# A change to a kernel

A Trainium2 kernel in Tile for eight cores. Each change is traced through the code before it is run; then its result is given, and at the end why.

## The reference

~~~python
import jax, jax.numpy as jnp
from jax import lax
import numpy as np
D_MODEL = 2048
BATCH = 1
SEQ = 512
DEPTH = 1
DEC_BATCH = 1
DEC_SEQ = 256
PAST_LEN = 128
MIX_WIDTH = D_MODEL
F_WIDTH = MIX_WIDTH // 2
F_GROUPS = 8
F_CH = F_WIDTH // F_GROUPS
A_WIDTH = MIX_WIDTH - F_WIDTH
HEAD_DIM = 64
N_Q_HEADS = A_WIDTH // HEAD_DIM
N_KV_HEADS = 4
GQA_GROUP = N_Q_HEADS // N_KV_HEADS
KV_WIDTH = N_KV_HEADS * HEAD_DIM
IN_WIDTH = F_WIDTH + A_WIDTH + 2 * KV_WIDTH
WINDOW = 128
BLOCK = 128
ROPE_THETA = 10000.0
D_FF = 4 * D_MODEL
EPS = 1e-6
NEG_INF = -1e30
kernel_name = "hymba_fnet_swa_encoder"
def rmsnorm(x, g):
    xf = x.astype(jnp.float32)
    y = xf * lax.rsqrt(jnp.mean(xf * xf, axis=-1, keepdims=True) + EPS)
    return (y * g.astype(jnp.float32)).astype(x.dtype)
def rope_tables(seq_len):
    inv_freq = 1.0 / (ROPE_THETA ** (jnp.arange(0, HEAD_DIM, 2, dtype=jnp.float32) / HEAD_DIM))
    pos = jnp.arange(seq_len, dtype=jnp.float32)
    ang = pos[:, None] * inv_freq[None, :]
    ang = jnp.concatenate([ang, ang], axis=-1)
    return jnp.cos(ang), jnp.sin(ang)
def apply_rope(x, cos, sin):
    half = HEAD_DIM // 2
    x1, x2 = x[..., :half], x[..., half:]
    rot = jnp.concatenate([-x2, x1], axis=-1)
    c = cos[None, :, None, :].astype(x.dtype)
    s = sin[None, :, None, :].astype(x.dtype)
    return x * c + rot * s
def fourier_mix(zf, w_f):
    spec = jnp.fft.fft2(zf.astype(jnp.float32), axes=(1, 3), norm='ortho')
    re = spec.real.astype(zf.dtype)
    return jnp.einsum('bsgc,gcd->bsgd', re, w_f)
def window_attention(q, k, v, sink):
    B, S = q.shape[0], q.shape[1]
    nb = S // BLOCK
    qb = q.reshape(B, nb, BLOCK, N_KV_HEADS, GQA_GROUP, HEAD_DIM)
    pad = ((0, 0), (BLOCK, BLOCK), (0, 0), (0, 0))
    kp = jnp.pad(k, pad).reshape(B, nb + 2, BLOCK, N_KV_HEADS, HEAD_DIM)
    vp = jnp.pad(v, pad).reshape(B, nb + 2, BLOCK, N_KV_HEADS, HEAD_DIM)
    kb = jnp.concatenate([kp[:, :-2], kp[:, 1:-1], kp[:, 2:]], axis=2)
    vb = jnp.concatenate([vp[:, :-2], vp[:, 1:-1], vp[:, 2:]], axis=2)
    scale = HEAD_DIM ** -0.5
    s = jnp.einsum('bnqhgd,bnkhd->bnhgqk', qb, kb).astype(jnp.float32) * scale
    blk = jnp.arange(nb)[:, None] * BLOCK
    qpos = blk + jnp.arange(BLOCK)[None, :]
    kpos = blk - BLOCK + jnp.arange(3 * BLOCK)[None, :]
    valid = (jnp.abs(qpos[:, :, None] - kpos[:, None, :]) <= WINDOW) \
        & (kpos >= 0)[:, None, :] & (kpos < S)[:, None, :]
    s = jnp.where(valid[None, :, None, None, :, :], s, NEG_INF)
    sink_l = sink.astype(jnp.float32).reshape(N_KV_HEADS, GQA_GROUP)[None, None, :, :, None, None]
    m = jnp.maximum(jnp.max(s, axis=-1, keepdims=True), sink_l)
    p = jnp.exp(s - m)
    p = p / (jnp.sum(p, axis=-1, keepdims=True) + jnp.exp(sink_l - m))
    o = jnp.einsum('bnhgqk,bnkhd->bnqhgd', p.astype(v.dtype), vb)
    return o.reshape(B, S, N_Q_HEADS, HEAD_DIM)
def hybrid_layer(x, ln_mix_g, w_in, w_fourier, attn_sink, out_norm_fourier_g,
                 out_norm_attn_g, w_out, ln_mlp_g, w_up, w_down):
    B, S, _ = x.shape
    h = rmsnorm(x, ln_mix_g)
    z = h @ w_in
    o1 = F_WIDTH
    o2 = o1 + A_WIDTH
    o3 = o2 + KV_WIDTH
    zf = z[..., :o1].reshape(B, S, F_GROUPS, F_CH)
    q = z[..., o1:o2].reshape(B, S, N_Q_HEADS, HEAD_DIM)
    k = z[..., o2:o3].reshape(B, S, N_KV_HEADS, HEAD_DIM)
    v = z[..., o3:].reshape(B, S, N_KV_HEADS, HEAD_DIM)
    of = fourier_mix(zf, w_fourier).reshape(B, S, F_WIDTH)
    cos, sin = rope_tables(S)
    q = apply_rope(q, cos, sin)
    k = apply_rope(k, cos, sin)
    oa = window_attention(q, k, v, attn_sink).reshape(B, S, A_WIDTH)
    mixed = jnp.concatenate([rmsnorm(of, out_norm_fourier_g), rmsnorm(oa, out_norm_attn_g)], axis=-1)
    x = x + mixed @ w_out
    h = rmsnorm(x, ln_mlp_g)
    u = jax.nn.relu(h @ w_up)
    x = x + (u * u) @ w_down
    return x
def setup_float32(seed: int = 0) -> dict:
    key = jax.random.key(0)
    ks = jax.random.split(key, 16)
    f32 = jnp.float32
    nrm = lambda k, shape, s: jax.random.normal(k, shape, f32) * s
    return {
        'x_prompt': nrm(ks[0], (BATCH, SEQ, D_MODEL), 1.0),
        'x_sample': nrm(ks[1], (DEC_BATCH, DEC_SEQ, D_MODEL), 1.0),
        'ln_mix_g': 1.0 + nrm(ks[2], (DEPTH, D_MODEL), 0.02),
        'w_in': nrm(ks[3], (DEPTH, D_MODEL, IN_WIDTH), D_MODEL ** -0.5),
        'w_fourier': nrm(ks[4], (DEPTH, F_GROUPS, F_CH, F_CH), F_CH ** -0.5),
        'attn_sink': nrm(ks[5], (DEPTH, N_Q_HEADS), 0.5),
        'out_norm_fourier_g': 1.0 + nrm(ks[6], (DEPTH, F_WIDTH), 0.02),
        'out_norm_attn_g': 1.0 + nrm(ks[7], (DEPTH, A_WIDTH), 0.02),
        'w_out': nrm(ks[8], (DEPTH, MIX_WIDTH, D_MODEL), MIX_WIDTH ** -0.5),
        'ln_mlp_g': 1.0 + nrm(ks[9], (DEPTH, D_MODEL), 0.02),
        'w_up': nrm(ks[10], (DEPTH, D_MODEL, D_FF), D_MODEL ** -0.5),
        'w_down': nrm(ks[11], (DEPTH, D_FF, D_MODEL), D_FF ** -0.5),
        'ln_final_g': 1.0 + nrm(ks[12], (D_MODEL,), 0.02),
    }
def trunk(x, ln_mix_g, w_in, w_fourier, attn_sink, out_norm_fourier_g,
          out_norm_attn_g, w_out, ln_mlp_g, w_up, w_down, ln_final_g):
    for l in range(DEPTH):
        x = hybrid_layer(x, ln_mix_g[l], w_in[l], w_fourier[l], attn_sink[l],
                         out_norm_fourier_g[l], out_norm_attn_g[l], w_out[l],
                         ln_mlp_g[l], w_up[l], w_down[l])
    return rmsnorm(x, ln_final_g)
def reference_float32(x_prompt, x_sample, ln_mix_g, w_in, w_fourier, attn_sink,
              out_norm_fourier_g, out_norm_attn_g, w_out, ln_mlp_g, w_up,
              w_down, ln_final_g):
    y_prompt = trunk(x_prompt, ln_mix_g, w_in, w_fourier, attn_sink, out_norm_fourier_g,
                     out_norm_attn_g, w_out, ln_mlp_g, w_up, w_down, ln_final_g)
    y_sample = trunk(x_sample, ln_mix_g, w_in, w_fourier, attn_sink, out_norm_fourier_g,
                     out_norm_attn_g, w_out, ln_mlp_g, w_up, w_down, ln_final_g)
    return (y_prompt, y_sample)
_drawn_inputs = setup_float32
def setup_float32(seed=0):
    import zlib
    import numpy as np
    out = dict(_drawn_inputs(seed))
    spreads = {}
    factors = {'attn_sink': 8.0,
     'out_norm_fourier_g': 5.141,
     'out_norm_attn_g': 5.351,
     'ln_mlp_g': 3.671,
     'ln_final_g': 2.914}
    for name, (base, spread) in spreads.items():
        noise = np.random.default_rng([zlib.crc32(name.encode()), seed]).standard_normal(out[name].shape)
        drawn = base * np.exp(spread * noise) if base else spread * noise
        out[name] = __import__('jax').numpy.asarray(drawn.astype(out[name].dtype))
    for name, factor in factors.items():
        out[name] = (out[name] * factor).astype(out[name].dtype)
    return out
def setup_inputs():
    return {k: jnp.asarray(v).astype(jnp.bfloat16) for k, v in setup_float32(0).items()}
def reference(**inputs):
    out = reference_float32(**{k: v.astype(jnp.float32) for k, v in inputs.items()})
    return jax.tree.map(lambda v: v.astype(jnp.bfloat16), out)
~~~

## The kernel

This version passes the check below. Lines that stand in the diff are not repeated here, as marked.

~~~python
# ... lines 1 to 3 stand in the diff
from concourse import mybir
BF = mybir.dt.bfloat16
F32 = mybir.dt.float32
ALU = mybir.AluOpType
ACT = mybir.ActivationFunctionType
AX = mybir.AxisListType
D = 2048
EPS = 1e-6
ALL8 = ("core_a", "core_b", "hbm")
def input_shard_spec():
    return {
        "w_up": (None, None, ALL8),
        "w_down": (None, ALL8, None),
        "w_out": (None, None, ALL8),
        "w_fourier": (None, ALL8, None, None),
        "attn_sink": (None, ALL8),
        "out_norm_fourier_g": (None, ALL8),
        "out_norm_attn_g": (None, ALL8),
        "ln_mlp_g": (None, ALL8),
    }
def _tables():
    j = np.arange(512)
    ang = 2.0 * np.pi * (np.outer(j, j) % 512) / 512.0
    cs = np.stack([np.cos(ang), np.sin(ang)])
    cs = cs.reshape(2, 4, 128, 512).transpose(2, 0, 1, 3)
    c = np.arange(128)
    ang = 2.0 * np.pi * (np.outer(c, c) % 128) / 128.0
    cc = np.stack([np.cos(ang), np.sin(ang)], axis=1)
    inv = 1.0 / (10000.0 ** (np.arange(0, 64, 2, dtype=np.float32) / 64))
    a = np.arange(512, dtype=np.float32)[None, :] * np.tile(inv, 4)[:, None].astype(np.float32)
    rope = np.stack([np.cos(a), np.sin(a)], axis=1)
    r = np.zeros((64, 64), np.float32)
    for m in range(32):
        r[m + 32, m] = -1.0
        r[m, m + 32] = 1.0
    rot = np.zeros((128, 128), np.float32)
    rot[:64, :64] = r
    rot[64:, 64:] = r
    kdup = np.zeros((128, 128), np.float32)
    kdup[:64, :64] = np.eye(64)
    kdup[:64, 64:] = np.eye(64)
    krot = np.zeros((128, 128), np.float32)
    krot[:64, :64] = r
    krot[:64, 64:] = r
    ident = np.eye(128)
    i, jj = np.arange(128)[:, None], np.arange(128)[None, :]
    mprev = np.where(jj >= i, 0.0, -1e30)
    mnext = np.where(jj <= i, 0.0, -1e30)
    sel = np.zeros((128, 240))
    for p in range(128):
        sel[p, 112 + p % 16] = 1.0
    small = np.concatenate([ident, rot, kdup, krot, mprev, mnext, cc.reshape(128, 256), sel], axis=1)
    blk = (i % 16 == jj % 16).astype(np.float32)
    b = ml_dtypes.bfloat16
    return cs.reshape(128, -1).astype(b), rope.reshape(128, -1).astype(b), small.astype(b), blk
def kernel(tc, ins, outs):
    nc = tc.nc
    G = [list(range(8))]
    cs_np, rope_np, small_np, blk_np = _tables()
    cs_d = nc.inline_tensor(cs_np, name="t_cs")
    rope_d = nc.inline_tensor(rope_np, name="t_rope")
    small_d = nc.inline_tensor(small_np, name="t_small")
    blk_d = nc.inline_tensor(blk_np, name="t_blk")
    pid = nc.partition_id()
    SEQ = {
# ... lines 69 to 81 stand in the diff
        ident, rot, kdup, krot, mprev, mnext = (small[:, i * 128 : (i + 1) * 128] for i in range(6))
        cc = small[:, 768:1024]
        sel = small[:, 1024:1264]
# ... lines 85 to 100 stand in the diff
            q["xT"] = ctile([128, 16, N], "xT" + k)
            q["mix"] = ctile([128, q["W"]], "mix" + k)
            q["mg"] = ctile([128, 8, q["W"]], "mg" + k)
            q["x1g"] = ctile([128, 2, N], "x1g" + k)
            q["x1"] = ctile([128, 2, N], "x1" + k)
            q["hg"] = ctile([128, 8, 2, N], "hg" + k)
            q["x1n"] = ctile([128, nt, 256], "x1n" + k)
            q["x1f"] = ctile([128, nt, 256], "x1f" + k)
# ... lines 109 to 122 stand in the diff
            sem_i[0] += 1
            inc = cc_ctx.remote_dma_broadcast_einops(dst, src, remote_sem=sem, **kw)
            cc_ctx.wait_inc(sem, inc, acquire=[dst])
        wk = tc.sbuf_pool(name="mid", bufs=2)
        wk = wk.__enter__()
        mid_pool = wk
        def mtile(shape, name, dt=BF):
            return mid_pool.tile(shape, dt, name=name, bufs=1)
        cs = mtile([128, 2, 4, 512], "cs")
        rope = mtile([128, 2, 512], "rope")
        win = mtile([128, 16, 384], "win")
        wf = mtile([128, 128], "wf")
# ... lines 135 to 222 stand in the diff
            nc.vector.tensor_copy(q["mix"][:, 2 * N + slot * nt : 2 * N + (slot + 1) * nt], ps[:, 0:nt])
# ... lines 224 to 290 stand in the diff
                    scs.append(sc)
                negm = st.tile([128, 2], F32, name="negm", tag="negm")
                nc.vector.scalar_tensor_tensor(negm[:], mx[:], -0.125, nsink[:], ALU.mult, ALU.min)
                es_ = st.tile([128, 2], F32, name="es_", tag="es_")
                nc.vector.tensor_tensor(es_[:], negm[:], sinkf[:], ALU.add)
# ... lines 296 to 301 stand in the diff
                nc.vector.reciprocal(rec[:], den[:])
                pt = ptp.tile([128, 8, 128], BF, name="ps_pt", tag="tp")
                nb = nk // 128
                for h in range(2):
                    nc.vector.tensor_scalar(prob[:, h, 0:nk], prob[:, h, 0:nk], rec[:, h : h + 1], None, ALU.mult)
                    for i in range(nb):
# ... lines 308 to 321 stand in the diff
            nc.vector.tensor_reduce(ss[:, 0 : 2 * nt], mg[:, :, 2 * N : 2 * N + 2 * nt].rearrange("p r j -> p j r"), AX.X, ALU.add)
# ... lines 323 to 352 stand in the diff
            pt = ptp.tile([128, 8, 128], BF, name="ps_n", tag="tp")
            for t in range(nt):
                for c in range(2):
                    nc.tensor.transpose(pt[:, 2 * t + c, :], q["x1"][:, c, t * 128 : (t + 1) * 128], ident)
            nc.vector.tensor_copy(q["x1n"][:].rearrange("p t n -> p (t n)"), pt[:, 0 : 2 * nt, :].rearrange("p t n -> p (t n)"))
            bcast(q["x1f"][:], q["x1n"][:], rearrange="R (S t) b n -> S (R t) b n", sizes=dict(S=8))
        def r2calc(k):
            q = SEQ[k]
            nt = q["nt"]
            ss = st.tile([128, 4], F32, name="ss2", tag="ss2")
            for t in range(nt):
                junk = late[0].tile([128, 256], BF, name="junk2", tag="junk2")
                nc.scalar.activation(junk[:], q["x1f"][:, t, :], ACT.Square, accum_out=ss[:, t : t + 1])
            ps = psm.tile([128, 512], F32, name="ps_r2", tag="sm")
            nc.tensor.matmul(ps[:, 0:nt], lhsT=blk[:], rhs=ss[:, 0:nt], start=True, stop=True)
# ... lines 368 to 384 stand in the diff
                ps = pmm.tile([128, 512], F32, name="ps_d", tag="mm")
# ... lines 386 to 396 stand in the diff
            acc = psm.tile([128, 512], F32, name="ps_f", tag="sm")
            for cb in range(8):
                nc.tensor.matmul(acc[:, 0:256], lhsT=sel[:, 112 - 16 * cb : 240 - 16 * cb], rhs=rs[:, cb * 256 : (cb + 1) * 256], start=(cb == 0), stop=(cb == 7))
            y = late[0].tile([128, 256], F32, name="y", tag="y")
            nc.vector.scalar_tensor_tensor(y[:], acc[:, 0:256], q["r2"][:, b : b + 1], q["x1f"][:, b, :], ALU.mult, ALU.add)
# ... lines 402 to 407 stand in the diff
            rstd(r[:], ps[:, 0:1], D, 1)
            o = late[0].tile([128, 256], BF, name="o", tag="o")
            nc.vector.scalar_tensor_tensor(o[:], y[:], r[:], gfin[:], ALU.mult, ALU.mult)
# ... lines 411 to 457 stand in the diff
~~~

## The check

Each version is built for the chip and then run in the instruction-level simulator with its race detector on. The run must end, and the outputs must be finite and agree with the reference within bounds. A version can fail by a data race, a semaphore race, a deadlock, NaN or inf, wrong values, a read of memory that it has not written, or a refusal by the build. The simulator fills memory that was never written with NaN and refuses most reads of bytes that still belong to an earlier tile. Tile gives a tile its slot at its first write; tiles of one tag take their slots in the order in which the code first writes them, while other ready work may be reordered; a deadlock over slots is found when the kernel is built. The race detector takes semaphore waits and drains, with what follows from them, as order. Queue order serves between TensorE's matmuls and transposes, except in the row-tile case below; on another engine it does not order a compute instruction's write after an earlier compute instruction's read, whatever the distance. It also counts as data races, when nothing orders them, two engines on one PSUM bank and 32-partition quadrant, reads included; two matmuls from different row tiles of one tiling mode into one bank and quadrant; and two Pool instructions in which different Q7 cores both read or both write the same 16 partitions, the cores being counted from each operand's start partition. A wait on an engine's compute instruction covers its earlier compute instructions. Most reads of SBUF or PSUM bytes last written under another tensor's name are refused, padding included.

## Change 1, to the kernel above

~~~diff
--- before.py
+++ after.py
@@ -1,3 +1,5 @@
+import itertools
+import contextlib
 import ml_dtypes
 import numpy as np
 import concourse.bass as bass
@@ -69,13 +71,13 @@
         "S": dict(x=ins["x_sample"], N=256, nt=2, out=outs[1], dft=1.0 / np.sqrt(256.0 * 128.0)),
         "P": dict(x=ins["x_prompt"], N=512, nt=4, out=outs[0], dft=1.0 / 256.0),
     }
-    import contextlib
     with contextlib.ExitStack() as es:
         cp = es.enter_context(tc.sbuf_pool(name="const", bufs=1))
         st = es.enter_context(tc.sbuf_pool(name="stat", bufs=4))
         ptp = es.enter_context(tc.psum_pool(name="ptp", bufs=2))
-        pmm = es.enter_context(tc.psum_pool(name="pmm", bufs=4))
+        pmm = es.enter_context(tc.psum_pool(name="pmm", bufs=3))
         psm = es.enter_context(tc.psum_pool(name="psm", bufs=2))
+        pop = es.enter_context(tc.psum_pool(name="pop", bufs=1))
         def ctile(shape, name, dt=BF):
             return cp.tile(shape, dt, name=name)
         small = ctile([128, small_np.shape[1]], "small")
@@ -85,16 +87,15 @@
         blk = ctile([128, 128], "blk", F32)
         wout = ctile([128, 16, 256], "wout")
         wup = ctile([128, 16, 1024], "wup")
-        g_in = ctile([128, 16], "g_in")
-        g_inf = ctile([128, 16], "g_inf", F32)
-        g_own = ctile([128, 4], "g_own")
-        g_ownf = ctile([128, 4], "g_ownf", F32)
+        gT = ctile([128, 20], "gT", F32)
+        g_inf, g_ownf = gT[:, 0:16], gT[:, 16:20]
         gfin = ctile([128, 256], "gfin")
         sink = ctile([128, 2], "sink")
         sinkf = ctile([128, 2], "sinkf", F32)
         nsink = ctile([128, 2], "nsink", F32)
         ones = ctile([128, 128], "ones")
         mhalf = ctile([128, 8], "mhalf", F32)
+        uT = ctile([128, 8, 512], "uT")
         for k, q in SEQ.items():
             N, nt = q["N"], q["nt"]
             q["W"] = 2 * N + 2 * nt
@@ -109,14 +110,15 @@
             q["r2"] = ctile([128, nt], "r2" + k, F32)
             fx = q["xT"][:].rearrange("p c n -> p (c n)")
             fm = q["mg"][:].rearrange("p r n -> p (r n)")
-            fh = q["hg"][:].rearrange("p r c n -> p (r c n)")
+            fu = wup[:].rearrange("p c n -> p (c n)")
             q["rs"] = [fx[:, i * D : (i + 1) * D] for i in range(nt)]
             q["ga"] = [fm[:, i * D : (i + 1) * D] for i in range(nt)]
-            q["xt"] = [fh[:, i * D : (i + 1) * D] for i in range(nt)]
+            xo = 0 if k == "S" else 2
+            q["xt"] = [fu[:, (i + xo) * D : (i + xo + 1) * D] for i in range(nt)]
         shared = []
         for k, q in SEQ.items():
             shared += [q["mg"][:], q["hg"][:], q["x1f"][:], q["xT"][:]]
-        cc_ctx = es.enter_context(tc.collective(replica_groups=G, shared_outs=shared, sems=18))
+        cc_ctx = es.enter_context(tc.collective(replica_groups=G, shared_outs=shared, sems=19))
         sem_i = [0]
         def bcast(dst, src, **kw):
             sem = cc_ctx.sems[sem_i[0]]
@@ -135,88 +137,105 @@
         cw = mtile([128, 256], "cw")
         for k, q in SEQ.items():
             q["R1"] = mtile([128, q["N"]], "R1" + k)
+        def load_x(k):
+            q = SEQ[k]
+            for t in range(q["nt"]):
+                nc.sync.dma_start(out=q["xt"][t], in_=q["x"][0, t * 128 : (t + 1) * 128, :])
         nc.vector.memset(ones[:], 1.0)
         nc.vector.memset(mhalf[:], -0.5)
-        sm_eng = nc.scalar
-        sm_eng.dma_start(out=small[:], in_=small_d[:, :])
-        sm_eng.dma_start(out=g_in[:], in_=ins["ln_mix_g"][0, :].rearrange("(c p) -> p c", p=128), allow_slow_non_contiguous=True)
-        def load_x(k):
-            q = SEQ[k]
-            for t in range(q["nt"]):
-                nc.sync.dma_start(out=q["xt"][t], in_=q["x"][0, t * 128 : (t + 1) * 128, :])
+        nc.scalar.dma_start(out=small[:], in_=small_d[:, :])
+        grow = mtile([20, 128], "grow")
+        nc.gpsimd.dma_start(out=grow[0:16, :], in_=ins["ln_mix_g"][0, :].rearrange("(c p) -> c p", p=128))
+        nc.gpsimd.dma_start(out=grow[16:17, :], in_=ins["out_norm_fourier_g"][0:1, :])
+        nc.gpsimd.dma_start(out=grow[17:18, :], in_=ins["out_norm_attn_g"][0:1, :])
+        nc.gpsimd.dma_start(out=grow[18:20, :], in_=ins["ln_mlp_g"][0, :].rearrange("(c p) -> c p", p=128))
+        nc.gpsimd.dma_start(out=sink[:], in_=ins["attn_sink"][0:1, :].to_broadcast([128, 2]))
+        nc.gpsimd.dma_start(out=wf[:], in_=ins["w_fourier"][0, 0, :, :])
         load_x("S")
         w_in = ins["w_in"]
         kv = pid // 2
-        for h in range(2):
-            cr = slice(8 * h, 8 * h + 8)
-            src = w_in[0, h * 1024 : (h + 1) * 1024, :].rearrange("(c p) n -> p c n", p=128)
-            nc.sync.dma_start(out=win[:, cr, 0:128], in_=src[:, :, bass.ds(pid * 128, 128)])
-            nc.sync.dma_start(out=win[:, cr, 128:256], in_=src[:, :, bass.ds(pid * 128 + 1024, 128)])
-            nc.sync.dma_start(out=win[:, cr, 256:320], in_=src[:, :, bass.ds(kv * 64 + 2048, 64)])
-            nc.sync.dma_start(out=win[:, cr, 320:384], in_=src[:, :, bass.ds(kv * 64 + 2304, 64)])
-        sm_eng.dma_start(out=rope[:], in_=rope_d[:, :].rearrange("p (a n) -> p a n", a=2))
-        sm_eng.dma_start(out=wf[:], in_=ins["w_fourier"][0, 0, :, :])
-        sm_eng.dma_start(out=g_own[:, 0:1], in_=ins["out_norm_fourier_g"][0, :].rearrange("(c p) -> p c", p=128), allow_slow_non_contiguous=True)
-        sm_eng.dma_start(out=g_own[:, 1:2], in_=ins["out_norm_attn_g"][0, :].rearrange("(c p) -> p c", p=128), allow_slow_non_contiguous=True)
-        sm_eng.dma_start(out=g_own[:, 2:4], in_=ins["ln_mlp_g"][0, :].rearrange("(c p) -> p c", p=128), allow_slow_non_contiguous=True)
-        sm_eng.dma_start(out=sink[:], in_=ins["attn_sink"][0:1, :].to_broadcast([128, 2]) if hasattr(ins["attn_sink"][0:1, :], "to_broadcast") else ins["attn_sink"][0:1, :].broadcast(0, 128))
+        src = w_in[0, :, :].rearrange("(c p) n -> p c n", p=128)
+        nc.sync.dma_start(out=win[:, :, 128:256], in_=src[:, :, bass.ds(pid * 128 + 1024, 128)])
+        nc.sync.dma_start(out=win[:, :, 256:320], in_=src[:, :, bass.ds(kv * 64 + 2048, 64)])
+        nc.sync.dma_start(out=win[:, :, 320:384], in_=src[:, :, bass.ds(kv * 64 + 2304, 64)])
+        nc.sync.dma_start(out=win[:, :, 0:128], in_=src[:, :, bass.ds(pid * 128, 128)])
+        nc.scalar.dma_start(out=rope[:], in_=rope_d[:, :].rearrange("p (a n) -> p a n", a=2))
         load_x("P")
         nc.sync.dma_start(out=cs[:], in_=cs_d[:, :].rearrange("p (a c n) -> p a c n", a=2, c=4))
         nc.sync.dma_start(out=wout[:], in_=ins["w_out"][0, :, :].rearrange("(c p) n -> p c n", p=128))
-        nc.sync.dma_start(out=blk[:], in_=blk_d[:, :])
+        nc.gpsimd.dma_start(out=blk[:], in_=blk_d[:, :])
         for c in range(8):
             sm = ins["ln_final_g"][c * 256 : (c + 1) * 256]
-            nc.sync.dma_start(out=gfin[c * 16 : (c + 1) * 16, :], in_=sm.rearrange("(o n) -> o n", o=1).to_broadcast([16, 256]))
-        for i in range(8):
-            nc.sync.dma_start(out=wup[:, 2 * i : 2 * i + 2, :], in_=ins["w_up"][0, i * 256 : (i + 1) * 256, :].rearrange("(c p) n -> p c n", p=128))
-        nc.vector.tensor_copy(g_inf[:], g_in[:])
-        nc.vector.tensor_copy(g_ownf[:], g_own[:])
-        nc.vector.tensor_copy(sinkf[:], sink[:])
-        nc.vector.tensor_scalar(nsink[:], sinkf[:], -1.0, None, ALU.mult)
+            nc.gpsimd.dma_start(out=gfin[c * 16 : (c + 1) * 16, :], in_=sm.rearrange("(o n) -> o n", o=1).to_broadcast([16, 256]))
+        SYNC = mybir.DependencyInfo(mybir.DependencyClass.Sync, mybir.DependencyReason.DATA)
+        def spaced(dmas):
+            for i in range(2, len(dmas)):
+                tc.add_manual_dep(dmas[i].ins, dmas[i - 2].ins.name, SYNC, reason="spaced loads")
+        spaced([nc.sync.dma_start(out=wup[:, 2 * i : 2 * i + 2, :], in_=ins["w_up"][0, i * 256 : (i + 1) * 256, :].rearrange("(c p) n -> p c n", p=128)) for i in range(8)])
         late, wdn = [], []
         def rstd(dst, src_ap, n, width, eps=EPS):
             t = st.tile([128, width], F32, name="rs_t", tag=f"rs_t{width}")
             nc.vector.tensor_scalar(t[:], src_ap, 1.0 / n, eps, ALU.mult, ALU.add)
             nc.gpsimd.tensor_tensor(dst, t[:], mhalf[:, 0:width], ALU.pow)
-        def trans_x(k):
-            q = SEQ[k]
-            for t in range(q["nt"]):
-                xt = q["xt"][t]
-                junk = wk.tile([128, D], BF, name="junk", tag="junk", bufs=1)
-                ss = st.tile([128, 1], F32, name="ss", tag="ss")
-                nc.scalar.activation(junk[:], xt, ACT.Square, accum_out=ss[:])
-                for h in range(2):
-                    ps = ptp.tile([128, 8, 128], BF, name="ps_tp", tag="tp")
-                    for c in range(8):
-                        nc.tensor.transpose(ps[:, c, :], xt[:, (8 * h + c) * 128 : (8 * h + c + 1) * 128], ident)
-                    dst = q["xT"][:, 8 * h : 8 * h + 8, t * 128 : (t + 1) * 128]
-                    if h == 0:
-                        nc.vector.tensor_copy(dst, ps[:])
-                    else:
-                        nc.scalar.copy(dst, ps[:])
-                r = st.tile([128, 1], F32, name="r1", tag="r1")
-                rstd(r[:], ss[:], D, 1)
-                dg = st.tile([128, 128], BF, name="dg", tag="dg")
-                nc.vector.tensor_scalar(dg[:], ident, r[:], None, ALU.mult)
-                pr = psm.tile([128, 512], F32, name="ps_r", tag="sm")
-                nc.tensor.matmul(pr[:, 0:128], lhsT=ones[:], rhs=dg[:], start=True, stop=True)
-                nc.scalar.copy(q["R1"][:, t * 128 : (t + 1) * 128], pr[:, 0:128])
-        def zproj(k):
+        def gains():
+            pg = ptp.tile([128, 8, 128], BF, name="ps_g", tag="tp")
+            nc.tensor.transpose(pg[:, 0, 0:20], grow[:], ident[0:20, 0:20])
+            nc.vector.tensor_copy(gT[:], pg[:, 0, 0:20])
+            nc.vector.tensor_copy(sinkf[:], sink[:])
+            nc.vector.tensor_scalar(nsink[:], sinkf[:], -1.0, None, ALU.mult)
+        def scale_win(lo, hi, eng):
+            for c in range(16):
+                w = win[:, c, lo:hi]
+                if eng == "v":
+                    nc.vector.tensor_scalar(w, w, g_inf[:, c : c + 1], None, ALU.mult)
+                else:
+                    nc.scalar.mul(w, w, g_inf[:, c : c + 1])
+        def channel_dft():
+            for a in range(2):
+                ps = psm.tile([128, 512], F32, name="ps_cw", tag="sm")
+                nc.tensor.matmul(ps[:, 0:128], lhsT=cc[:, a * 128 : (a + 1) * 128], rhs=wf[:], start=True, stop=True)
+                nc.scalar.mul(cw[:, a * 128 : (a + 1) * 128], ps[:, 0:128], 1.0 if a == 0 else -1.0)
+        def trans_x(k, t):
+            q = SEQ[k]
+            xt = q["xt"][t]
+            for h in range(2):
+                ps = ptp.tile([128, 8, 128], BF, name="ps_tp", tag="tp")
+                for c in range(8):
+                    nc.tensor.transpose(ps[:, c, :], xt[:, (8 * h + c) * 128 : (8 * h + c + 1) * 128], ident)
+                nc.vector.tensor_copy(q["xT"][:, 8 * h : 8 * h + 8, t * 128 : (t + 1) * 128], ps[:])
+        def square_x(k, t):
+            q = SEQ[k]
+            junk = uT[:, 0:4, :].rearrange("p c n -> p (c n)")
+            ss = st.tile([128, 1], F32, name="ss" + k, tag="ss" + k)
+            nc.scalar.activation(junk, q["xt"][t], ACT.Square, accum_out=ss[:])
+            q.setdefault("ss", []).append(ss)
+        def stat_x(k, t):
+            q = SEQ[k]
+            r = st.tile([128, 1], F32, name="r1", tag="r1")
+            rstd(r[:], q["ss"][t][:], D, 1)
+            dg = st.tile([128, 128], BF, name="dg", tag="dg")
+            nc.vector.tensor_scalar(dg[:], ident, r[:], None, ALU.mult)
+            pr = psm.tile([128, 512], F32, name="ps_r", tag="sm")
+            nc.tensor.matmul(pr[:, 0:128], lhsT=ones[:], rhs=dg[:], start=True, stop=True)
+            nc.vector.tensor_copy(q["R1"][:, t * 128 : (t + 1) * 128], pr[:, 0:128])
+        def zproj(k, m, per=4):
             q = SEQ[k]
             N = q["N"]
-            q["z"] = []
-            for m in range(3):
-                ps = pmm.tile([128, 512], F32, name="ps_z", tag="mm")
-                for c in range(16):
-                    nc.tensor.matmul(ps[:, 0:N], lhsT=win[:, c, m * 128 : (m + 1) * 128], rhs=q["xT"][:, c, :], start=(c == 0), stop=(c == 15))
-                z = wk.tile([128, N], BF, name=f"z{m}{k}", bufs=1)
-                nc.vector.tensor_tensor(z[:], ps[:, 0:N], q["R1"][:], ALU.mult)
-                q["z"].append(z)
+            ps = pmm.tile([128, 512], F32, name="ps_z", tag="mm")
+            for c in range(16):
+                nc.tensor.matmul(ps[:, 0:N], lhsT=win[:, c, m * 128 : (m + 1) * 128], rhs=q["xT"][:, c, :], start=(c == 0), stop=(c == 15))
+                if c % per == per - 1 and c < 15:
+                    yield
+            z = wk.tile([128, N], BF, name=f"z{m}{k}", bufs=1)
+            nc.vector.tensor_tensor(z[:], ps[:, 0:N], q["R1"][:], ALU.mult)
+            q[f"z{m}"] = z
+            yield
         def sumsq(k, src, slot):
             q = SEQ[k]
             N, nt = q["N"], q["nt"]
             sq = wk.tile([128, N], BF, name="sq", tag="sq" + k)
             nc.vector.tensor_tensor(sq[:], src, src, ALU.mult)
+            yield
             ps = psm.tile([128, 512], F32, name="ps_ss", tag="sm")
             for t in range(nt):
                 nc.tensor.matmul(ps[:, t : t + 1], lhsT=sq[:, t * 128 : (t + 1) * 128], rhs=ones[:, 0:1], start=True, stop=True)
@@ -224,67 +243,72 @@
         def fourier(k):
             q = SEQ[k]
             N, nt = q["N"], q["nt"]
-            zf = q["z"][0]
+            zf = q["z0"]
             ab = wk.tile([128, nt, 256], BF, name="ab" + k, bufs=1)
-            for t in range(nt):
+            for t in range(0, nt, 2):
                 ps = pmm.tile([128, 512], F32, name="ps_ab", tag="mm")
-                nc.tensor.matmul(ps[:, 0:256], lhsT=zf[:, t * 128 : (t + 1) * 128], rhs=cw[:], start=True, stop=True)
-                nc.scalar.copy(ab[:, t, :], ps[:, 0:256])
+                for i in range(2):
+                    nc.tensor.matmul(ps[:, i * 256 : (i + 1) * 256], lhsT=zf[:, (t + i) * 128 : (t + i + 1) * 128], rhs=cw[:], start=True, stop=True)
+                nc.scalar.copy(ab[:, t : t + 2, :].rearrange("p t n -> p (t n)"), ps[:])
+            yield
             ps = pmm.tile([128, 512], F32, name="ps_of", tag="mm")
             step = 512 // N
             for a in range(2):
                 for t in range(nt):
                     rhs = cs[:, a, t, 0 : 512 : step] if step > 1 else cs[:, a, t, :]
                     nc.tensor.matmul(ps[:, 0:N], lhsT=ab[:, t, a * 128 : (a + 1) * 128], rhs=rhs, start=(a == 0 and t == 0), stop=(a == 1 and t == nt - 1))
+                if a == 0 and k == "P":
+                    yield
             of = wk.tile([128, N], BF, name="of" + k, bufs=1)
             nc.scalar.mul(of[:], ps[:, 0:N], float(q["dft"]))
             nc.vector.tensor_scalar(q["mix"][:, 0:N], of[:], g_ownf[:, 0:1], None, ALU.mult)
-            sumsq(k, of[:], 0)
+            yield from sumsq(k, of[:], 0)
+            yield
         def ropes(k):
             q = SEQ[k]
             N, nt = q["N"], q["nt"]
-            zq, zkv = q["z"][1], q["z"][2]
-            def one(name, plain_ps, rot_ps, plain_sb=None):
+            zq, zkv = q["z1"], q["z2"]
+            def one(name, plain, rot_ps):
+                t2 = wk.tile([128, N], BF, name="t2", tag="t2" + k, bufs=1)
+                nc.vector.tensor_tensor(t2[:], plain, rope[:, 0, 0:N], ALU.mult)
                 t1 = wk.tile([128, N], BF, name="t1", tag="t1" + k, bufs=1)
                 nc.vector.tensor_tensor(t1[:], rot_ps, rope[:, 1, 0:N], ALU.mult)
-                t2 = wk.tile([128, N], BF, name="t2", tag="t2" + k, bufs=1)
-                nc.vector.tensor_tensor(t2[:], plain_sb if plain_sb is not None else plain_ps, rope[:, 0, 0:N], ALU.mult)
                 o = wk.tile([128, N], BF, name=name + k, bufs=1)
                 nc.vector.tensor_tensor(o[:], t1[:], t2[:], ALU.add)
                 return o
             pq = pmm.tile([128, 512], F32, name="ps_q", tag="mm")
             nc.tensor.matmul(pq[:, 0:N], lhsT=rot, rhs=zq[:], start=True, stop=True)
-            q["q"] = one("qr", None, pq[:, 0:N], zq[:])
-            pk = pmm.tile([128, 512], F32, name="ps_k", tag="mm")
+            pk = psm.tile([128, 512], F32, name="ps_k", tag="sm")
             nc.tensor.matmul(pk[:, 0:N], lhsT=kdup[0:64, :], rhs=zkv[0:64, :], start=True, stop=True)
-            pk2 = pmm.tile([128, 512], F32, name="ps_k2", tag="mm")
+            pk2 = psm.tile([128, 512], F32, name="ps_k2", tag="sm")
             nc.tensor.matmul(pk2[:, 0:N], lhsT=krot[0:64, :], rhs=zkv[0:64, :], start=True, stop=True)
-            q["k"] = one("kr", pk[:, 0:N], pk2[:, 0:N])
             v = wk.tile([128, nt, 64], BF, name="v" + k, bufs=1)
             pv = ptp.tile([128, 8, 128], BF, name="ps_v", tag="tp")
             for t in range(nt):
                 nc.tensor.transpose(pv[:, t, 0:64], zkv[64:128, t * 128 : (t + 1) * 128], ident[64:128, 64:128])
-            nc.vector.tensor_copy(v[:], pv[:, 0:nt, 0:64])
+            q["q"] = one("qr", zq[:], pq[:, 0:N])
+            q["k"] = one("kr", pk[:, 0:N], pk2[:, 0:N])
+            nc.scalar.copy(v[:], pv[:, 0:nt, 0:64])
             q["v"] = v
         def attention(k):
             q = SEQ[k]
             N, nt = q["N"], q["nt"]
             qr, kr, v = q["q"], q["k"], q["v"]
-            ops = pmm.tile([128, 512], F32, name="ps_o", tag="mm")
-            for b in range(nt):
+            ops = []
+            state = {}
+            def scores(b):
                 lo, hi = max(b - 1, 0), min(b + 1, nt - 1)
                 nk = (hi - lo + 1) * 128
                 mx = st.tile([128, 2], F32, name="mx", tag="mx")
                 sums = st.tile([128, 2], F32, name="sums", tag="sums")
-                prob = wk.tile([128, 2, 384], BF, name="prob", tag="prob")
+                prob = wk.tile([128, 2, 384], BF, name="prob", tag="prob", bufs=3)
                 scs = []
                 for h in range(2):
                     hp = slice(64 * h, 64 * h + 64)
                     sc = psm.tile([128, 512], F32, name="ps_s", tag="sm")
                     nc.tensor.matmul(sc[:, 0:nk], lhsT=qr[hp, b * 128 : (b + 1) * 128], rhs=kr[hp, lo * 128 : (hi + 1) * 128], start=True, stop=False)
-                    last = "n" if b + 1 <= hi else "p"
                     if lo < b:
-                        nc.tensor.matmul(sc[:, 0:128], lhsT=ident, rhs=mprev, start=False, stop=(last == "p"))
+                        nc.tensor.matmul(sc[:, 0:128], lhsT=ident, rhs=mprev, start=False, stop=(hi == b))
                     if hi > b:
                         nc.tensor.matmul(sc[:, nk - 128 : nk], lhsT=ident, rhs=mnext, start=False, stop=True)
                     nc.vector.reduce_max(mx[:, h : h + 1], sc[:, 0:nk], axis=AX.X)
@@ -296,6 +320,9 @@
                 for h in range(2):
                     nc.scalar.activation(prob[:, h, 0:nk], scs[h][:, 0:nk], ACT.Exp, bias=negm[:, h : h + 1], scale=0.125, accum_out=sums[:, h : h + 1])
                 nc.scalar.activation(es_[:], es_[:], ACT.Exp)
+                state[b] = (lo, hi, nk, sums, es_, prob)
+            def probs(b):
+                lo, hi, nk, sums, es_, prob = state[b]
                 den = st.tile([128, 2], F32, name="den", tag="den")
                 nc.vector.tensor_tensor(den[:], sums[:], es_[:], ALU.add)
                 rec = st.tile([128, 2], F32, name="rec", tag="rec")
@@ -308,14 +335,31 @@
                         nc.tensor.transpose(pt[:, h * nb + i, :], prob[:, h, i * 128 : (i + 1) * 128], ident)
                 pT = wk.tile([128, 6, 128], BF, name="pT", tag="pT")
                 nc.scalar.copy(pT[:, 0 : 2 * nb, :], pt[:, 0 : 2 * nb, :])
+                state[b] = (lo, nb, pT)
+            def values(b):
+                lo, nb, pT = state[b]
+                if not ops:
+                    ops.append(pop.tile([128, 512], F32, name="ps_o", tag="op"))
                 for h in range(2):
                     for i in range(nb):
-                        nc.tensor.matmul(ops[64 * h : 64 * h + 64, b * 128 : (b + 1) * 128], lhsT=v[:, lo + i, :], rhs=pT[:, h * nb + i, :], start=(i == 0), stop=(i == nb - 1))
+                        nc.tensor.matmul(ops[0][64 * h : 64 * h + 64, b * 128 : (b + 1) * 128], lhsT=v[:, lo + i, :], rhs=pT[:, h * nb + i, :], start=(i == 0), stop=(i == nb - 1))
+            for i in range(nt + 2):
+                if i >= 2:
+                    values(i - 2)
+                if 1 <= i <= nt:
+                    probs(i - 1)
+                if i < nt:
+                    scores(i)
+                yield
             oa = wk.tile([128, N], BF, name="oa" + k, bufs=1)
-            nc.scalar.copy(oa[:], ops[:, 0:N])
+            nc.scalar.copy(oa[:], ops[0][:, 0:N])
+            sq = sumsq(k, oa[:], 1)
+            next(sq)
             nc.vector.tensor_scalar(q["mix"][:, N : 2 * N], oa[:], g_ownf[:, 1:2], None, ALU.mult)
-            sumsq(k, oa[:], 1)
-        def outproj(k):
+            yield
+            list(sq)
+            yield
+        def outproj(k, per=4):
             q = SEQ[k]
             N, nt, mg = q["N"], q["nt"], q["mg"]
             ss = st.tile([128, 8], F32, name="ssm", tag="ssm")
@@ -323,30 +367,34 @@
             r = st.tile([128, 8], F32, name="rm", tag="rm")
             rstd(r[:, 0 : 2 * nt], ss[:, 0 : 2 * nt], 1024, 2 * nt)
             Rs = []
-            dg = wk.tile([128, 8, 128], BF, name="dgm", tag="dgm")
-            for j in range(2 * nt):
-                nc.vector.tensor_scalar(dg[:, j, :], ident, r[:, j : j + 1], None, ALU.mult)
-            for a in range(2):
-                pr = psm.tile([128, 512], F32, name="ps_R", tag="sm")
-                nc.tensor.matmul(pr[:, 0:N], lhsT=ones[:], rhs=dg[:, a * nt : (a + 1) * nt, :], start=True, stop=True)
-                R = wk.tile([128, N], F32, name="Rm", tag=f"Rm{a}{k}", bufs=1)
-                nc.scalar.copy(R[:], pr[:, 0:N])
-                Rs.append(R)
             for c in range(2):
                 pss = []
                 for a in range(2):
                     ps = pmm.tile([128, 512], F32, name="ps_w", tag="mm")
                     for rr in range(8):
                         nc.tensor.matmul(ps[:, 0:N], lhsT=wout[:, a * 8 + rr, c * 128 : (c + 1) * 128], rhs=mg[:, rr, a * N : (a + 1) * N], start=(rr == 0), stop=(rr == 7))
+                        if rr % per == per - 1:
+                            yield
                     pss.append(ps)
-                t1 = wk.tile([128, N], F32, name="w1", tag="w1" + k, bufs=1)
-                nc.vector.tensor_tensor(t1[:], pss[0][:, 0:N], Rs[0][:], ALU.mult)
-                t2 = wk.tile([128, N], F32, name="w2", tag="w2" + k, bufs=1)
-                nc.vector.tensor_tensor(t2[:], pss[1][:, 0:N], Rs[1][:], ALU.mult)
-                nc.vector.tensor_tensor(t1[:], t1[:], t2[:], ALU.add)
-                nc.vector.tensor_tensor(q["x1"][:, c, :], t1[:], q["xT"][:, bass.ds(pid * 2 + c, 1), :].rearrange("p o n -> p (o n)"), ALU.add)
+                if c == 0:
+                    dg = wk.tile([128, 8, 128], BF, name="dgm", tag="dgm", bufs=1)
+                    for j in range(2 * nt):
+                        nc.vector.tensor_scalar(dg[:, j, :], ident, r[:, j : j + 1], None, ALU.mult)
+                    for a in range(2):
+                        pr = psm.tile([128, 512], F32, name="ps_R", tag="sm")
+                        nc.tensor.matmul(pr[:, 0:N], lhsT=ones[:], rhs=dg[:, a * nt : (a + 1) * nt, :], start=True, stop=True)
+                        R = wk.tile([128, 512], F32, name="Rm", tag=f"Rm{a}", bufs=1)[:, 0:N]
+                        nc.scalar.copy(R, pr[:, 0:N])
+                        Rs.append(R)
+                t1 = wk.tile([128, 512], F32, name="w1", tag="w1", bufs=1)[:, 0:N]
+                nc.vector.tensor_tensor(t1, pss[0][:, 0:N], Rs[0], ALU.mult)
+                t2 = wk.tile([128, 512], F32, name="w2", tag="w2", bufs=1)[:, 0:N]
+                nc.vector.tensor_tensor(t2, pss[1][:, 0:N], Rs[1], ALU.mult)
+                nc.vector.tensor_tensor(t1, t1, t2, ALU.add)
+                nc.vector.tensor_tensor(q["x1"][:, c, :], t1, q["xT"][:, bass.ds(pid * 2 + c, 1), :].rearrange("p o n -> p (o n)"), ALU.add)
                 nc.vector.tensor_scalar(q["x1g"][:, c, :], q["x1"][:, c, :], g_ownf[:, 2 + c : 3 + c], None, ALU.mult)
             bcast(q["hg"][:], q["x1g"][:], repeat="R p c n -> S p R c n")
+            yield
         def x1nat(k):
             q = SEQ[k]
             nt = q["nt"]
@@ -368,17 +416,20 @@
             t_ = st.tile([128, 4], F32, name="t_r2", tag="t_r2")
             nc.vector.tensor_scalar(t_[:, 0:nt], ps[:, 0:nt], 1.0 / D, EPS, ALU.mult, ALU.add)
             nc.vector.reciprocal(q["r2"][:], t_[:, 0:nt])
-        def up(k):
+        def up(k, per=4):
             q = SEQ[k]
             N = q["N"]
             for m in range(8):
                 ps = pmm.tile([128, 512], F32, name="ps_u", tag="mm")
                 for c in range(16):
                     nc.tensor.matmul(ps[:, 0:N], lhsT=wup[:, c, m * 128 : (m + 1) * 128], rhs=q["hg"][:, c // 2, c % 2, :], start=(c == 0), stop=(c == 15))
-                a = late[0].tile([128, 512], BF, name="relu", tag="relu", bufs=2)[:, 0:N]
+                    if c % per == per - 1 and c < 15:
+                        yield
+                a = cp.tile([128, 512], BF, name="relu", tag="relu", bufs=2)[:, 0:N]
                 nc.scalar.activation(a, ps[:, 0:N], ACT.Relu)
                 nc.vector.tensor_tensor(uT[:, m, 0:N], a, a, ALU.mult)
-        def down(k, b):
+                yield
+        def down(k, b, split=False):
             q = SEQ[k]
             part = late[0].tile([128, D], BF, name="part", tag="part", bufs=3)
             for cg in range(4):
@@ -386,11 +437,22 @@
                 for m in range(8):
                     nc.tensor.matmul(ps[:], lhsT=uT[:, m, b * 128 : (b + 1) * 128], rhs=wdn[m][:, cg * 512 : (cg + 1) * 512], start=(m == 0), stop=(m == 7))
                 dst = part[:, cg * 512 : (cg + 1) * 512]
-                if cg % 2 == 0:
+                if split and cg == 3:
+                    nc.vector.tensor_copy(dst[:, 0:256], ps[:, 0:256])
+                    nc.scalar.copy(dst[:, 256:512], ps[:, 256:512])
+                elif cg % 2 == 0:
                     nc.vector.tensor_copy(dst, ps[:])
                 else:
                     nc.scalar.copy(dst, ps[:])
-            bcast(q["rs"][b], part[:], rearrange="R (S t) n -> S (R t) n", sizes=dict(S=8))
+                if split and cg == 1:
+                    bcast(q["rs"][b][:, 0:1024], part[:, 0:1024], rearrange="R (S t) n -> S (R t) n", sizes=dict(S=8))
+                if cg < 3:
+                    yield
+            if split:
+                bcast(q["rs"][b][:, 1024:2048], part[:, 1024:2048], rearrange="R (S t) n -> S (R t) n", sizes=dict(S=8))
+            else:
+                bcast(q["rs"][b], part[:], rearrange="R (S t) n -> S (R t) n", sizes=dict(S=8))
+            yield
         def final(k, b):
             q = SEQ[k]
             rs = q["rs"][b]
@@ -402,6 +464,7 @@
             ss = st.tile([128, 1], F32, name="ssf", tag="ssf")
             junk = late[0].tile([128, 256], BF, name="junk3", tag="junk3")
             nc.scalar.activation(junk[:], y[:], ACT.Square, accum_out=ss[:])
+            yield
             ps = psm.tile([128, 512], F32, name="ps_f2", tag="sm")
             nc.tensor.matmul(ps[:, 0:1], lhsT=blk[:], rhs=ss[:], start=True, stop=True)
             r = st.tile([128, 1], F32, name="rf", tag="rf")
@@ -411,47 +474,94 @@
             g = q["ga"][b]
             bcast(g, o[:], repeat="R (c t) n -> S (R t) (c n)", sizes=dict(c=8))
             nc.sync.dma_start(out=q["out"][0, b * 128 : (b + 1) * 128, :], in_=g)
-        trans_x("S")
-        for c in range(16):
-            nc.vector.tensor_scalar(win[:, c, :], win[:, c, :], g_inf[:, c : c + 1], None, ALU.mult)
-        for a in range(2):
-            ps = psm.tile([128, 512], F32, name="ps_cw", tag="sm")
-            nc.tensor.matmul(ps[:, 0:128], lhsT=cc[:, a * 128 : (a + 1) * 128], rhs=wf[:], start=True, stop=True)
-            nc.scalar.mul(cw[:, a * 128 : (a + 1) * 128], ps[:, 0:128], 1.0 if a == 0 else -1.0)
-        zproj("S")
-        trans_x("P")
-        fourier("S")
+            yield
+        def send_mix(k):
+            q = SEQ[k]
+            bcast(q["mg"][:], q["mix"][:], repeat="R p n -> S p R n")
+        chain = itertools.chain
+        def take(gen, n):
+            for _ in range(n):
+                next(gen, None)
+        def weave(steps, filler, n=1):
+            for _ in steps:
+                take(filler, n)
+        def once(f, *a):
+            f(*a)
+            yield
+        E = mybir.EngineType
+        ms = es.enter_context(tc.manual_schedule(engines={E.PE, E.Activation, E.DVE}))
+        trans_x("S", 0)
+        square_x("S", 0)
+        gains()
+        trans_x("S", 1)
+        square_x("S", 1)
+        scale_win(128, 256, "v")
+        scale_win(256, 384, "a")
+        channel_dft()
+        zq = zproj("S", 1, 16)
+        zk = zproj("S", 2, 16)
+        stat_x("S", 0)
+        stat_x("S", 1)
+        list(zq)
+        list(zk)
+        scale_win(0, 128, "v")
         ropes("S")
-        attention("S")
-        bcast(SEQ["S"]["mg"][:], SEQ["S"]["mix"][:], repeat="R p n -> S p R n")
-        zproj("P")
-        outproj("S")
-        fourier("P")
+        list(zproj("S", 0, 16))
+        def prep_p():
+            for t in range(4):
+                trans_x("P", t)
+                square_x("P", t)
+                yield
+            for t in range(4):
+                stat_x("P", t)
+            yield
+        fill = chain(prep_p(), zproj("P", 1), zproj("P", 2))
+        weave(attention("S"), fill, 1)
+        weave(fourier("S"), fill, 2)
+        send_mix("S")
+        list(fill)
         ropes("P")
-        attention("P")
-        bcast(SEQ["P"]["mg"][:], SEQ["P"]["mix"][:], repeat="R p n -> S p R n")
-        outproj("P")
+        fill = chain(zproj("P", 0), outproj("S"))
+        at = attention("P")
+        for i in range(3):
+            next(at)
+            take(fill, 2)
+        list(fill)
+        fill = up("S")
+        fo = fourier("P")
+        for _ in chain(fo, at):
+            take(fill, 2)
+        send_mix("P")
+        x1nat("S")
+        list(fill)
+        list(outproj("P"))
         mid_pool.release()
         lp = es.enter_context(tc.sbuf_pool(name="late", bufs=2, reuse_waits="tile"))
         late.append(lp)
+        loads = []
         for i in range(8):
             w = lp.tile([128, D], BF, name=f"wdn{i}", bufs=1)
-            nc.sync.dma_start(out=w[:], in_=ins["w_down"][0, i * 128 : (i + 1) * 128, :])
+            loads.append(nc.sync.dma_start(out=w[:], in_=ins["w_down"][0, i * 128 : (i + 1) * 128, :]))
             wdn.append(w)
-        uT_ = lp.tile([128, 8, 512], BF, name="uT", bufs=1)
-        uT = uT_[:]
-        x1nat("S")
-        up("S")
+        spaced(loads)
+        list(down("S", 0))
         x1nat("P")
         r2calc("S")
+        list(down("S", 1))
+        fill = chain(final("S", 0), final("S", 1))
+        u = up("P")
+        take(u, 4)
+        for _ in fill:
+            take(u, 4)
+        list(u)
         r2calc("P")
-        down("S", 0)
-        down("S", 1)
-        final("S", 0)
-        final("S", 1)
-        up("P")
         for b in range(4):
-            down("P", b)
+            d = down("P", b, split=(b == 3))
+            take(d, 2)
             if b:
-                final("P", b - 1)
-        final("P", 3)
+                f = final("P", b - 1)
+                next(f)
+                take(d, 1)
+                list(f)
+            list(d)
+        list(final("P", 3))
~~~

### Trace

1. Hunks in order.
 - Imports only.
 - PSUM: pmm goes from 4 to 3 and a new `pop` with 1 is added.
 - `gT` replaces four gain tiles. `uT` moves to the const pool.
 - `xt` becomes a view of `wup` instead of `hg`. `sems=19`.
 - Small DMAs move to Pool, `grow` is new, win loads are merged, wup loads are "spaced".
 - `gains`, `scale_win`, `channel_dft`, `trans_x`, `square_x`, `stat_x` are split out.
 - `zproj`, `sumsq`, `fourier`, `attention`, `outproj`, `up`, `down`, `final` become generators. ropes uses psm for `ps_k`, `ps_k2`.
 - `relu` moves to const. Rm, w1, w2 tags are shared by S and P. `down` gets `split`.
 - The driver weaves under `manual_schedule` for PE, Activation, DVE.

2. PSUM banks. ptp 2 + pmm 3 + psm 2 + pop 1 = 8 banks, exactly the eight of the partition. `ps_tp` is 8·128·2 = 2048 bytes, one bank. Full, but it fits.

3. Semaphores. S uses mix, hg, x1f, rs ×2, ga ×2 = 7. P uses mix, hg, x1f, ga ×4, and rs 3 + 2 for the split block = 12. The sum is 19, matching `sems=19`.

4. `xt` in `wup`. S takes rows of 2048 elements 0 and 1, P takes 2 to 5, out of 16·1024/2048 = 8. The wup load i writes `wup[:, 2i:2i+2]`, elements 2048i to 2048i+2047, so loads 0 to 5 overwrite x. Can a load land before the transposes and squares? Writer and readers are one tile, and Tile tracks WAR. But the loads are written before `trans_x` in the code: does dependency tracking see the program in trace order? In the code order `load_x("S")`, `load_x("P")`, then `spaced([... wup ...])` come first, and `trans_x("S", 0)` is called only at the driver. So the trace order is: write x, write w_up, read xt.

5. That must be followed through. Step 4 first assumed WAR, and this is corrected here. `spaced([nc.sync.dma_start(out=wup[:, 2*i : 2*i+2, :], ...) for i in range(8)])` stands in straight-line code, outside any def, between the gfin loop and `late, wdn = [], []`. `trans_x`, `square_x` below are only defs; their first calls follow `ms = es.enter_context(...)`. So when `nc.tensor.transpose(ps[:, c, :], xt[...])` is recorded, the last recorded writer of `wup[:, 0:2, :]` is wup load 0, not the x load. Tile's hook tracks RAW, WAR and WAW through tile access history as instructions are traced, so the transpose gets a RAW edge on the w_up load, and the load a WAW edge on the x load.

6. Could some line move the reads ahead? `load_x("S")` is called directly; the wup list comprehension executes at once and yields instructions, since `dmas[i].ins` is used. `manual_schedule` is entered later and fixes orders of PE, Activation, DVE; it does not name SP, and it cannot make an earlier traced write come after a later traced read. `add_manual_dep` only spaces load i after load i−2. Nothing defers the loads.

7. Run by hand. S block 0: `xt` = flat wup columns 0:2048, which are `wup[:, 0:2, :]`. Load 0 writes `w_up[0:256, 1024 columns]` there. `square_x("S", 0)` then sums w_up squares instead of x squares, and `trans_x` transposes w_up into `xT`. S block 1 receives load 1. P blocks 0 to 3 receive loads 2 to 5. All six x blocks are replaced before they are read.

8. What does this give? The bytes are written, under the same tensor `wup`, so neither the NaN fill nor the other-name refusal applies. All edges exist: x load, then w_up load by WAW, then reads by RAW, so no race. w_up values are about 2048^-0.5 = 0.022 in scale. Their mean square is about 4.9e-4, far above EPS 1e-6, so `rstd` is finite and h is normalised noise unrelated to x. The residual takes `q["xT"]` too, in `x1`. Outputs are finite and unrelated to the reference.

9. Other places: SBUF space. Const is near 144.6 KB: wup 32768, uT 8192, wout 8192, S 29768, P 59536, small 2528, relu 2048 and little ones. Mid adds to 63744: cs 8192, rope 2048, win 12288, wf, cw, R1 and grow 2560, z 4608, sq 3072, ab 3072, of 1536, t1 and t2 3072, qr and kr 3072, v 768, prob 4608, pT 3072, oa 1536, dgm 2048, Rm 4096, w 4096. stat is near 3.3 KB. The total is about 211.7 KB of about 212,800 bytes: tight, about 1.1 KB left.

10. `uT` as junk: squares write it on ACT, `up("S")` is traced after all squares, and DVE overwrites it with a Tile wait. Up P follows both S `down`s. No stale data.

11. Split copy: DVE reads `ps[:, 0:256]`, ACT reads `ps[:, 256:512]`, one bank and the same quadrants. The Trainium skill's PSUM page counts two readers as a collision; Tile serialises same-bank pairs of two engines within one tensor, which closes it.

12. Slot cycles. `outproj` holds two pmm slots across yields, with `zproj` finished ahead of it in the chain; `ps_of` of P is held beside one `ps_u`, at most two of three. `scores` takes both psm slots and frees them after its exps without a yield between. `ps_o` of S is copied before `values(0)` of P. No cycle is found.

13. `gains`: `grow` rows 0:16, 16, 17, 18:20 are all loaded before the transpose; gT columns 16 to 19 match `g_ownf` uses 0, 1, 2, 3. `nc.scalar.mul` with a per-partition scale is a form that ACTIVATE takes. Sound.

14. Weighing. The certain fault is the trace order: w_up loads overwrite x inside `wup` before any x read is recorded, on every schedule. It raises no tool message by itself. A build refusal over space remains possible, but the sum fits. The forecast is a run that ends with finite, wrong outputs.

Verdict before the run: it gives wrong values (chance of passing: 8 in 100).

### Result

The version gave wrong values.

~~~text
AssertionError: relative error 1.303676e+00 > 2e-2
assert 1.3036764415417779 < 0.02
~~~

## Trying a fix

Steps 5 to 7 found it: `xt` reads are recorded after the `wup` loads, so weights are normalised as x. That gives the message's relative error 1.303676e+00 against the limit 2e-2. The loads can be recorded after `prep_p` finishes and before `up("S")`.

~~~diff
--- before.py
+++ after.py
@@ -172,5 +172,4 @@
             for i in range(2, len(dmas)):
                 tc.add_manual_dep(dmas[i].ins, dmas[i - 2].ins.name, SYNC, reason="spaced loads")
-        spaced([nc.sync.dma_start(out=wup[:, 2 * i : 2 * i + 2, :], in_=ins["w_up"][0, i * 256 : (i + 1) * 256, :].rearrange("(c p) n -> p c n", p=128)) for i in range(8)])
         late, wdn = [], []
         def rstd(dst, src_ap, n, width, eps=EPS):
@@ -521,4 +520,5 @@
         send_mix("S")
         list(fill)
+        spaced([nc.sync.dma_start(out=wup[:, 2 * i : 2 * i + 2, :], in_=ins["w_up"][0, i * 256 : (i + 1) * 256, :].rearrange("(c p) n -> p c n", p=128)) for i in range(8)])
         ropes("P")
         fill = chain(zproj("P", 0), outproj("S"))
~~~

By the end of `list(fill)` before `ropes("P")`, `prep_p` is exhausted, so all six x blocks are read before the moved loads are recorded; they then wait for those reads, and `up("S")` waits for them. Space, slots and the 19 semaphores stay as they were. The loads now wait on PE and Activation, but no earlier work there needs them. A numeric fault hidden behind the wrong x is the remaining risk, and it looks small. Chance of passing: 88 in 100.

The patched version passed the check.

The run confirms that with the loads recorded after `prep_p` every value meets the bound; no chip run was made. This cures the fault: the reads now come first. Each load gains only the waits its own bytes need, but `spaced` holds 6 and 7, which touch no x, behind 4 and 5. Recording 6, 7, 0 and 1 earlier, inside `prep_p`, is another place to mend.

## Why change 1 failed

The deciding rule is the language's tracing: Tile derives RAW, WAR and WAW edges from the order in which accesses are written. In the earlier passing kernel `xt` lay in `hg`, whose next write, the `hg` broadcast, is written after the x reads. The wrong order is in the built program itself, so a chip would compute wrong values too (not run).

The trace in hindsight. Steps 5 to 8 decided it: step 5 corrected step 4's opening guess of a WAR edge, and step 7 mapped loads 0 to 5 onto the six blocks. The recounts of steps 2 and 3 hold: 8 banks, 7 + 12 = 19 semaphores. Step 6 rested on a reading of `manual_schedule`, whose code is not printed; the result agrees with it. That the failing run reached a comparison settles the doubts of steps 9 and 12: space was accepted and no slot deadlock was found. The patched version passed with only the place of the `wup` loads changed, so no second fault was hidden from the check.

To carry over. When a change moves a staging view into another tensor's buffer, find where the buffer's own load stands in the written order: Tile keeps that order, so a load written after the staging write and before the staged reads replaces the data with no race reported.
